# A change to a kernel

A Trainium2 kernel in Tile. Each change is traced through the code before it is run; then its result is given, and at the end why.

## The inputs

From the reference program:

~~~python
D_MODEL = 1024
BATCH = 1
SEQ = 512
DEPTH = 2
GRID_W = 64
CTX_LEN = 256
D_CONV = 512
CONV_K = 31
D_SSD = 512
SSD_HEADDIM = 64
SSD_HEADS = D_SSD // SSD_HEADDIM
SSD_GROUPS = 2
SSD_STATE = 128
SSD_CONV_K = 5
SSD_CHUNK = 128
D_BC = SSD_GROUPS * SSD_STATE
D_XBC = D_SSD + 2 * D_BC
D_MIX = D_CONV + D_SSD
D_IN = 2 * D_CONV + D_SSD + D_XBC + 2 * SSD_HEADS
MOE_GROUPS = 4
MOE_PER_GROUP = 4
N_EXPERTS = MOE_GROUPS * MOE_PER_GROUP
MOE_TOPK = 2
EXPERT_FF = 256
RMS_EPS = 1e-6
LN_EPS = 1e-5
kernel_name = "hymba_conformer_ssd_hmoe_prefix_dit"
_drawn_inputs = setup_inputs
def setup_inputs(seed: int = 0) -> dict:
    key = jax.random.key(seed)
    ks = iter(jax.random.split(key, 40))
    f32 = jnp.float32
    def nrm(shape, scale):
        return scale * jax.random.normal(next(ks), shape, f32)
    def gain(shape):
        return 1.0 + nrm(shape, 0.02)
    dt0 = jnp.exp(jax.random.uniform(next(ks), (DEPTH, 2, SSD_HEADS), f32,
                                     math.log(1e-3), math.log(1e-1)))
    return {
        "x": nrm((BATCH, SEQ, D_MODEL), 1.0),
        "c": nrm((BATCH, D_MODEL), 1.0),
        "ctx": nrm((BATCH, CTX_LEN, D_MODEL), 1.0),
        "c_ctx": nrm((D_MODEL,), 1.0),
        "w_ada": nrm((DEPTH, D_MODEL, 6 * D_MODEL), 0.5 * D_MODEL ** -0.5),
        "b_ada": nrm((DEPTH, 6 * D_MODEL), 0.02),
        "g_mix": gain((DEPTH, D_MODEL)),
        "g_ffn": gain((DEPTH, D_MODEL)),
        "w_in": nrm((DEPTH, D_MODEL, D_IN), D_MODEL ** -0.5),
        "conv_w": nrm((DEPTH, CONV_K, D_CONV), CONV_K ** -0.5),
        "conv_b": nrm((DEPTH, D_CONV), 0.02),
        "conv_ln_g": gain((DEPTH, D_CONV)),
        "conv_ln_b": nrm((DEPTH, D_CONV), 0.02),
        "ssd_conv_w": nrm((DEPTH, SSD_CONV_K, D_XBC), SSD_CONV_K ** -0.5),
        "ssd_conv_b": nrm((DEPTH, D_XBC), 0.02),
        "dt_bias": dt0 + jnp.log(-jnp.expm1(-dt0)),
        "a_log": jnp.log(jax.random.uniform(next(ks), (DEPTH, 2, SSD_HEADS), f32, 1.0, 16.0)),
        "d_skip": gain((DEPTH, SSD_HEADS)),
        "ssd_norm_g": gain((DEPTH, D_SSD)),
        "w_out": nrm((DEPTH, D_MIX, D_MODEL), D_MIX ** -0.5),
        "w_router_group": nrm((DEPTH, D_MODEL, MOE_GROUPS), D_MODEL ** -0.5),
        "b_router_group": nrm((DEPTH, MOE_GROUPS), 0.01),
        "w_router_expert": nrm((DEPTH, D_MODEL, N_EXPERTS), D_MODEL ** -0.5),
        "b_router_expert": nrm((DEPTH, N_EXPERTS), 0.01),
        "w_gate": nrm((DEPTH, N_EXPERTS, D_MODEL, EXPERT_FF), D_MODEL ** -0.5),
        "w_up": nrm((DEPTH, N_EXPERTS, D_MODEL, EXPERT_FF), D_MODEL ** -0.5),
        "w_down": nrm((DEPTH, N_EXPERTS, EXPERT_FF, D_MODEL), EXPERT_FF ** -0.5),
        "g_final": gain((D_MODEL,)),
    }
def setup_inputs(seed=0):
    import zlib
    import numpy as np
    out = dict(_drawn_inputs(seed))
    spreads = {}
    factors = {'ctx': 3.786,
     'c_ctx': 3.158,
     'g_mix': 3.989,
     'g_ffn': 3.431,
     'conv_b': 4.487,
     'conv_ln_g': 7.657,
     'conv_ln_b': 6.524,
     'ssd_conv_b': 4.738,
     'd_skip': 64.0,
     'ssd_norm_g': 6.37,
     'b_router_group': 8.0,
     'b_router_expert': 8.0,
     'g_final': 9.855}
    for name, (base, spread) in spreads.items():
        noise = np.random.default_rng([zlib.crc32(name.encode()), seed]).standard_normal(out[name].shape)
        drawn = base * np.exp(spread * noise) if base else spread * noise
        out[name] = jnp.asarray(drawn.astype(out[name].dtype))
    for name, factor in factors.items():
        out[name] = (out[name] * factor).astype(out[name].dtype)
    return out
~~~

## The kernel

This version passes the check below. Parts that the changes do not touch are left out, as marked.

~~~python
from contextlib import ExitStack
import concourse.bass as bass
import concourse.tile as tile
from concourse import mybir
from concourse.bass import ds
from concourse._compat import with_exitstack
F32 = mybir.dt.float32
F32R = mybir.dt.float32r
BF = mybir.dt.bfloat16
I32 = mybir.dt.int32
AF = mybir.ActivationFunctionType
OP = mybir.AluOpType
AX = mybir.AxisListType
PSUM = bass.MemoryType.PSUM
DRAM = bass.MemoryType.DRAM
P = 128
D = 1024
NL, NX = 512, 256
NT = NL + NX
K8 = 8
NE = 16
NH = 8
RMS_EPS = 1e-6
# ... lines 24 to 28 left out
def bcast(src, offset, ap):
    return bass.AP(tensor=src.tensor, offset=src.offset + offset, ap=ap)
# ... lines 31 to 46 left out
def hybrid_kernel(ctx: ExitStack, tc: tile.TileContext, x, c, ctxt, c_ctx, w_ada, b_ada, g_mix, g_ffn,
# ... lines 48 to 52 left out
    V, G, S, T = nc.vector, nc.gpsimd, nc.scalar, nc.tensor
    const = ctx.enter_context(tc.tile_pool(name="const", bufs=1))
    main = ctx.enter_context(tc.tile_pool(name="main", bufs=1))
    sml = ctx.enter_context(tc.tile_pool(name="sml", bufs=2))
    psum = ctx.enter_context(tc.tile_pool(name="psum", bufs=2, space=PSUM))
    dram = ctx.enter_context(tc.tile_pool(name="dram", bufs=1, space=DRAM))
    def mm_tile():
        return psum.tile([P, 1024], F32, name="mm")
    def tp_tile():
        return psum.tile([P, 512], F32, name="tp")
    def sm_tile():
        return psum.tile([P, 512], F32, name="sm")
    def chunk(src, i):
        return src[i * P:(i + 1) * P, :].rearrange("p (s f) -> p s f", s=2)
    def halves(t):
        return t.rearrange("p (s f) -> p s f", s=2)
# ... lines 69 to 80 left out
    X = load_x()
    ones = const.tile([P, P], F32, name="ones")
    V.memset(ones, 1.0)
    inv512 = const.tile([P, P], F32, name="inv512")
    V.memset(inv512, 1.0 / 512.0)
    def tri(name, pat, cm, op, dt=F32):
        t = const.tile([P, P], dt, name=name)
# ... lines 88 to 90 left out
    ident = tri("ident", 1, -1, OP.is_equal)
    LE = tri("LE", 1, -1, OP.is_ge)
    GE = tri("GE", -1, 1, OP.is_ge)
    GT = tri("GT", -1, 1, OP.is_gt)
    LT = tri("LT", 1, -1, OP.is_gt)
    LEm, GEm = [const.tile([P, P], F32, name=n) for n in ("LEm", "GEm")]
    for dst, src in ((LEm, LE), (GEm, GE)):
        V.tensor_scalar(dst, src, src[:, 63:64], None, op0=OP.subtract)
    LTb = const.tile([P, P], BF, name="LTb")
    V.tensor_copy(LTb, LT)
    onesb = const.tile([P, P], BF, name="onesb")
    V.memset(onesb, 1.0)
    sel8 = const.tile([P, 4, 2], F32, name="sel8")
    G.affine_select(out=sel8, in_=ones[:, 0:8].rearrange("p (j s) -> p j s", s=2),
                    pattern=[[-32, 4], [-1, 2]], compare_op=OP.is_equal, fill=0.0, base=0,
                    channel_multiplier=1)
    selsum = const.tile([P, 20], F32, name="selsum")
    tmp4 = startp.tile([P, 4, 20], F32, name="tmp4")
    G.affine_select(out=tmp4, in_=ones[:, 0:80].rearrange("p (j s) -> p j s", s=20),
                    pattern=[[-32, 4], [-1, 20]], compare_op=OP.is_equal, fill=0.0, base=0,
                    channel_multiplier=1)
    V.tensor_reduce(selsum, tmp4.rearrange("p j s -> p s j"), axis=AX.X, op=OP.add)
    iota128 = const.tile([P, P], F32, name="iota128")
    G.iota(iota128, pattern=[[1, P]], base=0, channel_multiplier=0, allow_small_or_imprecise_dtypes=True)
    tokid = const.tile([P, 2, 6], F32, name="tokid")
    G.iota(tokid[:, 0], pattern=[[0, 6]], base=0, channel_multiplier=1, allow_small_or_imprecise_dtypes=True)
    G.iota(tokid[:, 1], pattern=[[1, 6]], base=0, channel_multiplier=0, allow_small_or_imprecise_dtypes=True)
    zrow = const.tile([P, 8], F32, name="zrow")
    V.memset(zrow, 0.0)
    w4 = const.tile([P, 4], F32, name="w4")
    for j in range(4):
        G.memset(w4[:, j:j + 1], float(8 >> j))
    exp0 = const.tile([P, 1], F32, name="exp0")
    S.activation(exp0, zrow[:, 0:1], AF.Exp)
    lg = const.tile([P, 6, 20], F32, name="lg")
    mhalf = const.tile([P, 8], F32, name="mhalf")
    V.memset(mhalf, -0.5)
    def columns(rows, n, name, pool=const):
        ps = sm_tile()
        T.transpose(ps[:, :n], rows, ident[:n, :n])
        t = pool.tile([P, n], F32, name=name)
        V.tensor_copy(t, ps[:, :n])
        return t
    ccol = columns(crow, 16, "ccol", startp)
    csil = startp.tile([P, 16], F32, name="csil")
    S.activation(csil, ccol, AF.Silu)
    cstat = const.tile([P, K8, 16, 2], F32, name="cstat")
    V.tensor_copy(cstat, csil.rearrange("p (s k) -> p k s", s=2)[:, :, None, :].to_broadcast([P, K8, 16, 2]))
    start_stack.close()
# ... lines 140 to 146 stand in the diff
    av = const.tile([P, 2, 16], F32, name="av")
    block0, capv, rowsh = [const.tile([P, 2, 16], F32, name=n) for n in ("block0", "capv", "rowsh")]
    for l in range(2):
        for p, static, b, row, n in places(CAPS[l]):
            j = p + NE - NS if static else p
            G.memset(block0[:, l, j:j + 1], 128.0 * b)
            G.memset(capv[:, l, j:j + 1], float(n))
            G.memset(rowsh[:, l, j:j + 1], float(P * b - row))
    def params():
        prow = main.tile([120, P], F32, name="t4", bufs=8)
        for off, n, src in ((0, 8, conv_b), (8, 8, conv_ln_g), (16, 8, conv_ln_b), (24, 16, ssd_conv_b)):
            nc.sync.dma_start(out=prow[off:off + n, :], in_=src.rearrange("l (k p) -> (l k) p", p=P))
        nc.sync.dma_start(out=prow[40:120, :], in_=ssd_conv_w.rearrange("l t (k p) -> (l t k) p", p=P))
        cwrow = main.tile([124, 2, P], F32, name="t4", bufs=8)
        nc.sync.dma_start(out=cwrow, in_=conv_w.rearrange("l t (k p) -> (t k) l p", p=P))
# ... lines 162 to 169 stand in the diff
        nc.sync.dma_start(out=wr[:, :, :, 4:20].rearrange("p l k e -> p (l k) e"),
                    in_=w_re.rearrange("l (k p) e -> p (l k) e", p=P))
        for rows, dst in ((prow, pcol), (cwrow[:, 0], cwcol[0]), (cwrow[:, 1], cwcol[1])):
            n = dst.shape[1]
            ps = sm_tile()
            T.transpose(ps[:, :n], rows, ident[:n, :n])
            V.tensor_copy(dst, ps[:, :n])
        S.activation(av, alog, AF.Exp)
        V.tensor_scalar(av, av, -1.0, None, op0=OP.mult)
    adad = {}
    adaT = {}
    def ada_steps(l, t):
        bt = main.tile([P, 512], F32, name="ad", bufs=3)
        nc.sync.dma_start(out=bt, in_=bcast(b_ada, l * 6144 + t * 2048, [[512, 4], [0, 32], [1, 512]]))
        gm = None
        if t != 1:
            gm = main.tile([P, 512], F32, name="ad", bufs=3)
# ... lines 187 to 189 left out
            nc.sync.dma_start(out=gm[lo:lo + 64, :], in_=bcast(src, l * D, [[512, 2], [0, 32], [1, 512]]))
            V.tensor_scalar(bt[lo:lo + 64, :], bt[lo:lo + 64, :], 1.0, None, op0=OP.add)
        ps = sm_tile()
        for k in range(K8):
            w = main.tile([P, 2048], F32, name="wraw", bufs=3)
            nc.sync.dma_start(out=w, in_=w_ada[l, k * P:(k + 1) * P, t * 2048:(t + 1) * 2048])
            for j in range(4):
                T.matmul(ps[32 * j:32 * j + 32, :], cstat[:, k].rearrange("p r s -> p (r s)"),
                         w[:, j * 512:(j + 1) * 512], start=(k == 0), stop=(k == K8 - 1))
            if k < K8 - 1:
                yield
        sb = bt
# ... lines 202 to 216 stand in the diff
        yield
    queue = []
    def ada_fill(n):
        while n and queue:
            if next(queue[0], "end") == "end":
                queue.pop(0)
            else:
                n -= 1
    def shift1(l, k, s):
        return adaT[l][:, k % 4, k // 4, s:s + 1]
    def gain1(l, k, s):
        return adaT[l][:, k % 4, 2 + k // 4, s:s + 1]
    def row_bcast(l, *which, tile=None):
        r = main.tile([P, 2, 2, 512], F32, name="wraw", bufs=3) if tile is None else tile
        for i, (t, jj, s) in enumerate(which):
            nc.sync.dma_start(out=r[:, i], in_=bcast(adad[l, t], (64 * jj + s) * 512,
                                                     [[0, P], [32 * 512, 2], [1, 512]]))
        return [r[:, i] for i in range(len(which))]
    def rstd_of(ss, n, width, eps):
        ms = sml.tile([P, 8], F32, name="ms")
        V.tensor_scalar(ms[:, :n], ss[:, :n], 1.0 / width, eps, op0=OP.mult, op1=OP.add)
        r = sml.tile([P, 8], F32, name="rstd")
        G.tensor_tensor(r[:, :n], ms[:, :n], mhalf[:, :n], op=OP.pow)
        return r
    streams = ((0, 4, 0, NL, 0), (4, 6, NL, NT, 1))
    def sumsq(src, ss, i):
        junk = main.tile([P, D], F32, name="t4", bufs=8)
        S.activation(halves(junk), src, AF.Square, accum_out=ss[:, i:i + 1])
    def big(q, dt=F32R):
        ts = (main.tile([P, K8, NL], dt, name=f"HL{q}"), main.tile([P, K8, NX], dt, name=f"HC{q}"))
        return lambda k, a, b: ts[0][:, k, a:b] if a < NL else ts[1][:, k, a - NL:b - NL]
    def modulate(src, n, hi, lo, scale, bias, mode):
        t = main.tile([P, 512], F32, name="ad", bufs=3)
        if mode == 0:
            V.tensor_scalar(t[:, :n], src, scale, bias, op0=OP.mult, op1=OP.add)
        else:
            S.activation(t[:, :n], src, AF.Identity, scale=scale, bias=bias)
        S.copy(hi, t[:, :n])
        (G if mode == 2 else V).tensor_sub(lo, t[:, :n], hi)
    def xcol(X, i, k):
        return X[:, k // 4, i, (k % 4) * P:(k % 4 + 1) * P]
    def norm_in(X, begin):
        ss = sml.tile([P, 8], F32, name="ss")
        for c0, c1, t0, t1, s in streams:
            for i in range(c0, c1):
                sumsq(X[:, :, i, :], ss, i)
            r = rstd_of(ss[:, c0:c1], c1 - c0, D, RMS_EPS)
            for i in range(c0, c1):
                V.tensor_scalar(X[:, :, i, :], X[:, :, i, :], r[:, i - c0:i - c0 + 1], None, op0=OP.mult)
        st = ExitStack()
        raw = st.enter_context(tc.tile_pool(name="rawp", bufs=1)).tile([P, K8, NT], F32, name="raw")
        for c0, c1, t0, t1, s in streams:
            for k in range(K8):
                ps = tp_tile()
                for i in range(c0, c1):
                    T.transpose(ps[:, (i - c0) * P:(i - c0 + 1) * P], xcol(X, i, k), ident)
                (S.copy if k % 2 else V.tensor_copy)(raw[:, k, t0:t1], ps[:, :t1 - t0])
        for _ in ada_steps(0, 0):
# ... lines 275 to 278 left out
        for k in range(K8):
# ... lines 280 to 284 left out
    def norm_pair(h, i0, combine):
        dg = []
        for i in (i0, i0 + 1):
            junk = combine(i)
            ss = sml.tile([P, 8], F32, name="ss")
            S.activation(halves(junk), X[:, :, i, :], AF.Square, accum_out=ss[:, 0:1])
            r = rstd_of(ss, 1, D, RMS_EPS)
            d = main.tile([P, P], F32, name="diag", bufs=2)
            V.tensor_scalar(d, ident, r[:, 0:1], None, op0=OP.mult)
            dg.append(d)
        d0, d1, s = i0 * P, (i0 + 2) * P, i0 // 4
        for k in range(0, K8, 2):
            if i0 == 0:
# ... lines 298 to 300 left out
            else:
                ps = (sm_tile if i0 == 2 and k >= 4 else tp_tile)()
            for j in range(4):
                T.matmul(ps[:, j * P:(j + 1) * P], xcol(X, i0 + j % 2, k + j // 2), dg[j % 2], start=True, stop=True)
            t = main.tile([P, 512], F32, name="ad", bufs=3)
# ... lines 306 to 315 left out
            t = main.tile([P, kper, w], F32, name="wp", bufs=2)
# ... lines 317 to 327 left out
            hi = main.tile([P, kper, t.shape[2]], F32R, name="t4", bufs=8)
            lo = main.tile([P, kper, t.shape[2]], F32R, name="t4", bufs=8)
# ... lines 330 to 333 left out
    def weights(reqs, eng, first=()):
        raw = [load_w(*reqs[0])]
        nxt = None
        for i in range(len(reqs)):
            cur = nxt if nxt is not None else split_w(raw.pop(0), (*first, eng)[0])
            nxt = None
            if i + 1 < len(reqs):
                raw.append(load_w(*reqs[i + 1]))
                nxt = split_w(raw.pop(0), (*first[i + 1:], eng)[0])
            yield cur
    def mm3(dst, k, lh, ll, rh, rl):
        T.matmul(dst, lh, rh, start=(k == 0), stop=False)
        T.matmul(dst, lh, rl, start=False, stop=False)
        T.matmul(dst, ll, rh, start=False, stop=(k == K8 - 1))
# ... lines 348 to 357 left out
    slotc = const.tile([P, 2, 6], I32, name="slotc")
    for l in range(2):
# ... lines 360 to 362 left out
        if l == 0:
            hh, hl = norm_in(X, lambda: first.append(next(stream)))
            queue.extend(ada_steps(*lt) for lt in ((0, 1), (0, 2), (1, 0)))
        else:
            first.append(nxt_first)
            hh, hl = h1 = big(0), big(1)
            for i0 in (0, 2):
                norm_pair(h1, i0, combine)
# ... lines 371 to 380 left out
        def proj_T(wh, wl, full):
            ps = mm_tile()
            for k in range(K8):
# ... lines 384 to 388 left out
        for i in range(4):
            wh, wl = first.pop() if first else next(stream)
            ps = proj_T(wh, wl, not last)
            S.activation(vt[i][:, :ng], ps[:, :ng], AF.Sigmoid)
# ... lines 393 to 402 left out
        def z_chunk(half, i, wh, wl):
# ... lines 404 to 408 left out
            ps = mm_tile() if half else tp_tile()
            for k in range(K8):
                mm3(ps[:, a:n], k, hh(k, i * P, (i + 1) * P), hl(k, i * P, (i + 1) * P),
                    wh(k, a, n), wl(k, a, n))
            if not only_dt:
                S.activation(zs[:, i, half * 256:half * 256 + 256], ps[:, 0:256], AF.Silu)
            if half == 0:
                V.tensor_add(dtr[:, :, i, :], ps[:, 256:272].rearrange("p (d h) -> p d h", d=2),
                             dtb[:, l].rearrange("p (d h) -> p d h", d=2))
        wh, wl = next(stream)
        for i in range(6):
            z_chunk(0, i, wh, wl)
        ada_fill(3)
        nch = 6
# ... lines 423 to 439 stand in the diff
            V.tensor_scalar(hn, hn, 2.0 / d, None, op0=OP.add)
        V.tensor_mul(hn, hn, u)
        V.scalar_tensor_tensor(f96(dts), f96(dtr), 0.0, hn, op0=OP.max, op1=OP.add)
        V.tensor_mul(dA, dts, av[:, l].rearrange("p (d h) -> p d h", d=2)[:, :, None, :].to_broadcast([P, 2, 6, 8]))
        ex = mixp.tile([P, 3, 2, 6, 8], F32, name="ex")
        ncum = mixp.tile([P, 2, 6, 8], F32, name="ncum")
        cumd = dram.tile([96, P], F32, name=f"cumd{l}")
        def decays():
            ps = sm_tile()
            dAf, dAb = dA[:, 0].rearrange("p c h -> p (c h)"), dA[:, 1].rearrange("p c h -> p (c h)")
            for a, b, m, r in ((0, 48, LE, dAf), (48, 96, GE, dAb), (96, 144, GT, dAf), (144, 192, LT, dAb),
                               (192, 288, ones, f96(dA)), (288, 336, LEm, dAf), (336, 384, GEm, dAb)):
                T.matmul(ps[:, a:b], m, r, start=True, stop=True)
            S.activation(ex.rearrange("p q d c h -> p (q d c h)"), ps[:, :288], AF.Exp)
            V.tensor_mul(ex[:, 1], ex[:, 1], dts)
            V.tensor_scalar(f96(ncum), ps[:, 288:384], -1.0, None, op0=OP.mult)
            pt = tp_tile()
            T.transpose(pt[0:96, 0:P], f96(ncum), ident)
            cumT = main.tile([P, 512], F32, name="ad", bufs=3)
            V.tensor_scalar(cumT[0:96, 0:P], pt[0:96, 0:P], -1.0, None, op0=OP.mult)
# ... lines 460 to 466 left out
        def xbc_tile(ct):
# ... lines 468 to 470 left out
            xpt = main.tile([P, 776], F32, name="t4", bufs=8)
            for a, b in ((0, 2), (514, 518), (774, 776)):
                G.memset(xpt[:, a:b], 0.0)
            S.copy(xpt[:, 2:514], ps[:, 0:512])
            n = 512
            if full:
                S.copy(xpt[:, 518:774], ps[:, 512:768])
                n = 772
            xa = main.tile([P, 772], F32, name="t4", bufs=8)
            for tap in range(5):
                col = pcol[:, 40 + (l * 5 + tap) * 8 + ct:41 + (l * 5 + tap) * 8 + ct]
                if tap == 0:
                    V.tensor_scalar(xa[:, :n], xpt[:, 0:n], col, None, op0=OP.mult)
                else:
                    V.scalar_tensor_tensor(xa[:, :n], xpt[:, tap:tap + n], col, xa[:, :n],
                                           op0=OP.mult, op1=OP.add)
            bcol = pcol[:, 24 + l * 8 + ct:25 + l * 8 + ct]
            segs = ((0, 512, 0), (512, 768, 516))[:2 if full else 1]
            for t0, t1, a0 in segs:
# ... lines 490 to 495 left out
                S.activation(dst, xa[:, a0:a0 + t1 - t0], AF.Silu, bias=bcol)
                if ct < 4:
                    pt = tp_tile()
                    nch = (t1 - t0) // P
                    for q in range(nch):
                        T.transpose(pt[:, q * P:(q + 1) * P], dst[:, q * P:(q + 1) * P], ident)
                    c0 = t0 // P
                    S.copy(xs[:, c0:c0 + nch, ct * P:(ct + 1) * P],
                           pt[:, :nch * P].rearrange("p (c f) -> p c f", f=P))
        for n, ct in enumerate(cts[:6]):
# ... lines 506 to 520 left out
        def fill(n):
            for _ in range(n):
# ... lines 523 to 558 left out
        def ln_steps():
# ... lines 560 to 582 left out
            pr = mm_tile()
# ... lines 584 to 594 left out
        sng = main.tile([P, 512], F32, name="ad", bufs=3)
# ... lines 596 to 601 left out
        for c in (4, 5, 0, 3, 1, 2):
            xw = main.tile([P, 2, 512], F32, name="t4", bufs=8)
            G.tensor_mul(v4(xw), hview(xs[:, c, :])[:, None].to_broadcast([P, 2, NH, 64]), both(ex[:, 1], c, 64))
            pt = tp_tile()
# ... lines 606 to 627 left out
        prev = ({5: 4, 0: 5, 1: 0, 2: 1, 3: 2}, {4: 5, 3: 4, 2: 3, 1: 2, 0: 1})
# ... lines 629 to 660 left out
        def inside(c, Y):
# ... lines 662 to 674 left out
            ss = sml.tile([P, 8], F32, name="ss")
            S.activation(yT, Y, AF.Square, accum_out=ss[:, 0:1])
            r = rstd_of(ss, 1, 512.0, RMS_EPS)
            V.scalar_tensor_tensor(Y, Y, r[:, 0:1], sng, op0=OP.mult, op1=OP.mult)
        def turn_y(c, Y):
            pt = tp_tile()
            for f in range(4):
                T.transpose(pt[:, f * P:(f + 1) * P], Y[:, f * P:(f + 1) * P], ident)
            p3 = pt.rearrange("p (f t) -> p f t", f=4)
            ks = slice(4, 8)
            S.copy(mh(ks, c * P, (c + 1) * P), p3)
            V.tensor_sub(ml(ks, c * P, (c + 1) * P), p3, mh(ks, c * P, (c + 1) * P))
        for _ in ln:
# ... lines 688 to 690 left out
        def out_weights(n4):
            raw, hi, lo = [], [], []
            if n4 == 2:
                t2 = main.tile([P, 2, 4, 256], F32R, name="wraw", bufs=3)
            for h in range(2):
                raw.append(main.tile([P, 4, 256], F32, name="wp", bufs=2))
                nc.sync.dma_start(out=raw[h], in_=w_out[l][512 * h:512 * h + 512, 256 * n4:256 * n4 + 256]
                                  .rearrange("(k p) n -> p k n", p=P))
            for h in range(2):
                if n4 == 2:
# ... lines 701 to 703 left out
                else:
                    hi.append(main.tile([P, 4, 256], F32R, name="t4", bufs=8))
                    lo.append(main.tile([P, 4, 256], F32R, name="t4", bufs=8))
                S.copy(hi[h], raw[h])
                (V if n4 == 0 else G).tensor_sub(lo[h], raw[h], hi[h])
            return [(lambda k, a, b, t=t: t[k // 4][:, k % 4, a:b]) for t in (hi, lo)]
        def residual(i):
            src = (chunk(xsave, i) if last else chunk(x[0], i)) if i < 4 else chunk(ctxt[0], i - 4)
            nc.sync.dma_start(out=X1[:, :, i, :], in_=src)
        def out_proj(n4, w, i0):
            wh, wl = w
            cs = slice(256 * (n4 % 2), 256 * (n4 % 2) + 256)
            ps = mm_tile()[:, 0:512]
            for i in range(i0, i0 + 2):
                d = ps[:, (i - i0) * 256:(i - i0 + 1) * 256]
                for k in range(K8):
                    mm3(d, k, mh(k, i * P, (i + 1) * P), ml(k, i * P, (i + 1) * P), wh(k, 0, 256), wl(k, 0, 256))
            t = main.tile([P, 2, 256], F32, name="ad", bufs=3)
            V.tensor_mul(t, ps.rearrange("p (c f) -> p c f", c=2),
                         rows[i0 // 4][:, n4 // 2, None, cs].to_broadcast([P, 2, 256]))
            xc = X1[:, n4 // 2, i0:i0 + 2, cs]
            V.tensor_add(xc, xc, t)
        X1 = xz
        order = tuple(range(ng // P))
        K3 = mixp.tile([P, 3, NH, P], F32, name="v")
        E = ((K3[:, 0], K3[:, 1]), (K3[:, 2], Sc[:, 2:4].rearrange("p a (h q) -> p (a h) q", q=P)))
        def split_conv(cts):
            for ct in cts:
                for t0, t1 in ((0, NL), (NL, NT))[:1 if last else 2]:
                    S.copy(mh(ct, t0, t1), acc[:, ct, t0:t1])
# ... lines 734 to 739 left out
        ws, units, Ys = {}, [], {}
        for c in order:
            Ys[c] = scores(c)
            if c < order[-1]:
                prep(c + 1)
            if units:
                out_proj(*units.pop(0))
# ... lines 747 to 750 left out
            if c < 2 or c == 4:
                ws[min(c, 2)] = out_weights(min(c, 2))
            if c and c % 2 == 0:
                units += [(n4, ws[n4], c - 2) for n4 in range(2)]
        turn_y(c, Ys[c])
        residual(c)
        for n4 in range(2, 4):
            if n4 not in ws:
                ws[n4] = out_weights(n4)
        for u in units + [(n4, ws[n4], c - 1) for n4 in range(2)]:
            out_proj(*u)
        nchk = 4 if last else 6
        ntok = nchk * P
# ... lines 764 to 808 stand in the diff
        items, M_x = places(CAPS[l]), MAXOV[l]
        size = [min(P, n - j) for *_, n in items for j in range(0, n, P)]
        NB, nrow = len(size), sum(size)
        nblk = NB + M_x
        nst = NB * P
        ysl = dram.tile([nrow + 1, D], F32, name=f"ysl{l}")
        nc.sync.dma_start(out=ysl[nrow:nrow + 1, :].rearrange("o (p k) -> (o p) k", p=P), in_=zrow)
        def part(m, q):
            if m % 2 == 0 or q == 0:
# ... lines 818 to 821 left out
                else:
                    gu = [main.tile([P, 2048], F32R, name="wraw", bufs=3) for _ in range(2)]
# ... lines 824 to 826 left out
            return [t[:, 0:2048], t[:, 2048:4096]], [main.tile([P, D], F32R, name="wp", bufs=2) for _ in range(2)]
        def load_piece(e, j):
            t = moep.tile([P, D], F32, name="raw", bufs=6)
# ... lines 830 to 834 left out
            return t
        raw, gu, dn = {}, {}, {}
        raw[0] = [load_piece(0, j) for j in range(6)]
        before = moep.tile([P, 16, 16], F32, name="before")
        G.affine_select(out=before, in_=ones[:, 0:1, None].to_broadcast([P, 16, 16]), pattern=[[1, 16], [-1, 16]],
                        compare_op=OP.is_gt, fill=0.0, base=0, channel_multiplier=0)
# ... lines 841 to 887 stand in the diff
            ms = [(onesb, j) for j in range(c)] + ([(LTb, c)] if c < C else [])
            for j, (m, q) in enumerate(ms):
# ... lines 890 to 900 stand in the diff
        rest = rt("rest", 2, C)
        V.tensor_copy(tv[:, :, :, 2], wts)
        V.tensor_sub(rest, wts, tv[:, :, :, 2])
        V.tensor_copy(tv[:, :, :, 3], rest)
        V.tensor_sub(tv[:, :, :, 4], rest, tv[:, :, :, 3])
        tv = tv.rearrange("p q c v -> p (q c) v")
        TW = rt("TW", 2 * C, NS, 5, dt=BF)
        V.tensor_mul(TW, OH.rearrange("p q c e -> p (q c) e")[:, :, 0:NS, None].to_broadcast([P, 2 * C, NS, 5]),
                     tv[:, :, None, :].to_broadcast([P, 2 * C, NS, 5]))
        def token_weight(pt, n, idx, cw):
            p3 = pt[:, :5 * n].rearrange("p (b v) -> p b v", v=5)
            tid = rt(f"tid{n}", n)
            V.tensor_scalar(tid, p3[:, :, 1], 128.0, None, op0=OP.mult)
            V.tensor_tensor(idx, tid, p3[:, :, 0], op=OP.add)
            V.tensor_reduce(cw, p3[:, :, 2:5], axis=AX.X, op=OP.add)
        Rc = rt("Rc", C + 1, 16)
        V.tensor_copy(Rc, pk[:, :(C + 1) * 16].rearrange("p (c e) -> p c e", e=16))
        R, cnt = Rc[:, :C], Rc[:, C]
        idx0, cw0 = rt("idx0", NS, dt=I32), rt("cw0", NS)
        for e in range(NS):
            RK = main.tile([P, C, P], BF, name="t4", bufs=8)
            V.tensor_tensor(RK, iota128[:, None, :].to_broadcast([P, C, P]),
                            R[:, :, e:e + 1].to_broadcast([P, C, P]), op=OP.is_equal)
            pt = sm_tile()
            for c in range(2 * C):
                T.matmul(pt[:, 0:5], RK[:, c % C, :], TW[:, c, e, :], start=(c == 0), stop=(c == 2 * C - 1))
            token_weight(pt, 1, idx0[:, e:e + 1], cw0[:, e:e + 1])
        def split_load(i, engs, nxt):
# ... lines 929 to 931 left out
            for j, (r, eng) in enumerate(zip(raw.pop(i), engs)):
                hi, lo = [p[0][j // 2][:, j % 2 * D:(j % 2 + 1) * D] if j < 4 else p[1][j % 2] for p in parts]
                S.copy(hi, r)
                eng.tensor_sub(lo, r, hi)
                if nxt is not None:
                    raw[i + 1].append(load_piece(nxt, j))
        def gather(icol, n=P):
            xg = main.tile([P, D], F32, name="t4", bufs=8)
            G.indirect_dma_start(out=xg[:n], out_offset=None, in_=h2d,
                                 in_offset=bass.IndirectOffsetOnAxis(ap=icol[:n], axis=0))
            return xg
        def turned(xg, n=P):
            xg3 = xg.rearrange("t (p k) -> t k p", k=K8)
            for h in range(2):
                pt = tp_tile()
                for k in range(4):
                    T.transpose(pt[:, k * P:k * P + n], xg3[:n, 4 * h + k, :], ident[:n, :n])
                yield slice(4 * h, 4 * h + 4), pt.rearrange("p (k t) -> p k t", k=4)[:, :, :n]
        def turn(xg, n):
            xh, xl = [main.tile([P, K8, P], F32R, name="t4", bufs=8)[:, :, :n] for _ in range(2)]
            for ks, pt in turned(xg, n):
                S.copy(xh[:, ks, :], pt)
                V.tensor_sub(xl[:, ks, :], pt, xh[:, ks, :])
            return xh, xl
        def swiglu(ph, wcol, n=P):
            hid = main.tile([P, 512], F32, name="ad", bufs=3)[:n, 0:256]
            S.activation(hid, ph[:n, 0:256], AF.Silu)
            V.scalar_tensor_tensor(hid, hid, wcol[:n], ph[:n, 256:512], op0=OP.mult, op1=OP.mult)
            return hid
        def up(w, xT, ph, q, n):
            xh, xl = xT
            for k in range(K8):
                fs = slice(k * 256, (k + 1) * 256)
                mm3(ph[:n, q * 256:(q + 1) * 256], k, xh[:, k, :], xl[:, k, :], w[0][q][:, fs], w[1][q][:, fs])
        def turned_hid(hid, n=P):
            pt = sm_tile()
            h3 = hid.rearrange("t (p k) -> t k p", k=2)
            for k in range(2):
                T.transpose(pt[:, k * P:k * P + n], h3[:, k, :], ident[:n, :n])
            return pt[:, 0:256].rearrange("p (k t) -> p k t", k=2)[:, :, :n]
        def turn_hid(hid, n):
            pt = turned_hid(hid, n)
            hT = main.tile([P, 2, 2, P], F32R, name="ad", bufs=3)[:, :, :, :n]
            S.copy(hT[:, 0], pt)
            V.tensor_sub(hT[:, 1], pt, hT[:, 0])
            return hT
        def down(w, hT, b):
            py, n = mm_tile(), size[b]
            for k in range(2):
                for x_, j in ((0, 0), (0, 1), (1, 0)):
                    for h in range(2):
                        T.matmul(py[:n, h * 512:(h + 1) * 512], hT[:, x_, k, :], w[j][k][:, h * 512:(h + 1) * 512],
                                 start=(k == 0 and x_ == 0 and j == 0), stop=(k == 1 and x_ == 1))
            y = main.tile([P, D], F32, name="t4", bufs=8)
# ... lines 986 to 995 left out
        def slot_tokens():
            RK = [main.tile([P, C, P], BF, name="t4", bufs=8) for q in range(2)]
# ... lines 998 to 1000 left out
            BO = main.tile([P, 2 * C, nblk], BF, name="ad", bufs=3)
            V.tensor_tensor(BO, iota128[:, None, :nblk].to_broadcast([P, 2 * C, nblk]),
                            bf.rearrange("p q c -> p (q c)")[:, :, None].to_broadcast([P, 2 * C, nblk]), op=OP.is_equal)
            BV = main.tile([P, 2 * C, nblk, 5], BF, name="t4", bufs=8)
            V.tensor_mul(BV, BO[:, :, :, None].to_broadcast([P, 2 * C, nblk, 5]),
                         tv[:, :, None, :].to_broadcast([P, 2 * C, nblk, 5]))
            pt = mm_tile()
# ... lines 1008 to 1037 left out
        sqPO = main.tile([P, 2, 16, 16], F32, name="ad", bufs=3)
# ... lines 1039 to 1063 left out
        V.tensor_reduce(ninc, sq, axis=AX.X, op=OP.add)
        Dv = rt("Dv", 16)
        V.tensor_scalar(Dv, ninc, 128.0, float(nst), op0=OP.mult, op1=OP.add)
# ... lines 1067 to 1076 left out
        slot, row = rt("slot", 2, C), rt("row", 2, C)
        V.tensor_reduce(slot, OHS, axis=AX.X, op=OP.add)
# ... lines 1079 to 1081 left out
        V.tensor_scalar(bi, sloti, 7, None, op0=OP.arith_shift_right)
        V.tensor_scalar(ri, sloti, 127, None, op0=OP.bitwise_and)
# ... lines 1084 to 1088 left out
        for i, b, new in blocks:
# ... lines 1090 to 1093 left out
            hT = turn_hid(hid, size[b - 1]) if b else None
# ... lines 1095 to 1110 left out
        with tc.For_i(0, nrun) as i:
# ... lines 1112 to 1119 left out
            xT = main.tile([P, K8, P], F32, name="t4", bufs=8)
# ... lines 1121 to 1127 left out
            hT = main.tile([P, 512], F32, name="ad", bufs=3)
# ... lines 1129 to 1134 left out
            y = main.tile([P, D], F32, name="t4", bufs=8)
# ... lines 1136 to 1145 left out
                    t = main.tile([P, D], F32, name="t4", bufs=8)
                    V.tensor_mul(halves(t), halves(py), grow[s])
                    V.tensor_add(X1[:, :, j, :], X1[:, :, j, :], halves(t))
        bufs = []
# ... lines 1150 to 1160 left out
                bufs.extend(main.tile([P, D], F32, name="t4", bufs=8) for j in range(2))
# ... lines 1162 to 1172 left out
        X = X1
    for i in range(4):
        o = combine(i)
        ss = sml.tile([P, 8], F32, name="ss")
# ... lines 1177 to 1206 left out
~~~

## The check

Each version is built for the chip and then run in the instruction-level simulator with its race detector on. The run must end, and the outputs must be finite and agree with the reference within bounds. A version can fail by a data race, a semaphore race, a deadlock, NaN or inf, wrong values, a read of memory that it has not written, or a refusal by the build. The simulator fills memory that was never written with NaN and refuses most reads of bytes that still belong to an earlier tile. Tile gives a tile its slot at its first write; tiles of one tag take their slots in the order in which the code first writes them, while other ready work may be reordered; a deadlock over slots is found when the kernel is built.

## Change 1, to the kernel above

~~~diff
--- before.py
+++ after.py
@@ -140,7 +140,7 @@
     dtb = const.tile([P, 2, 16], F32, name="dtb")
     alog = const.tile([P, 2, 16], F32, name="alog")
     dsk = const.tile([P, 2, 8], F32, name="dsk")
-    rb = const.tile([P, 2, 20], F32, name="rb")
+    rb = const.tile([P, 2, 2, 20], F32, name="rb")
     wr = const.tile([P, 2, K8, 32], F32, name="wr")
     pcol = const.tile([P, 120], F32, name="pcol")
     cwcol = [const.tile([P, 124], F32, name=f"cwcol{l}") for l in range(2)]
@@ -162,8 +162,9 @@
         nc.sync.dma_start(out=dtb.rearrange("p l e -> p (l e)"), in_=bcast(dt_bias, 0, [[0, P], [1, 32]]))
         nc.sync.dma_start(out=alog.rearrange("p l e -> p (l e)"), in_=bcast(a_log, 0, [[0, P], [1, 32]]))
         nc.sync.dma_start(out=dsk.rearrange("p l e -> p (l e)"), in_=bcast(d_skip, 0, [[0, P], [1, 16]]))
-        nc.sync.dma_start(out=rb[:, :, 0:4], in_=bcast(b_rg, 0, [[0, P], [4, 2], [1, 4]]))
-        nc.sync.dma_start(out=rb[:, :, 4:20], in_=bcast(b_re, 0, [[0, P], [16, 2], [1, 16]]))
+        for s in range(2):
+            nc.sync.dma_start(out=rb[:, :, s, 0:4], in_=bcast(b_rg, 0, [[0, P], [4, 2], [1, 4]]))
+            nc.sync.dma_start(out=rb[:, :, s, 4:20], in_=bcast(b_re, 0, [[0, P], [16, 2], [1, 16]]))
         V.memset(wr, 0.0)
         nc.sync.dma_start(out=wr[:, :, :, 0:4].rearrange("p l k e -> p (l k) e"),
                     in_=w_rg.rearrange("l (k p) e -> p (l k) e", p=P))
@@ -202,15 +203,22 @@
         V.tensor_add(sb, ps, bt)
         if gm is not None:
             V.tensor_mul(sb, sb, gm)
-        if t == 0:
+        if t < 2:
             ps = sm_tile()
             for cc in range(4):
                 T.matmul(ps[:, cc * 8:cc * 8 + 8], sb[:, cc * P:(cc + 1) * P],
                          sel8.rearrange("p j s -> p (j s)"), start=True, stop=True)
-            at = const.tile([P, 4, 4, 2], F32, name=f"adaT{l}")
+            at = const.tile([P, 4, 4, 2], F32, name="adaT")
             V.tensor_copy(at.rearrange("p c j s -> p (c j s)"), ps[:, 0:32])
+        if t == 0:
             adaT[l] = at
-        else:
+        if t == 1:
+            for s in range(2):
+                for k in range(K8):
+                    T.matmul(ps[:, 32 + 20 * s:52 + 20 * s], at[:, k % 4, 2 + k // 4, s:s + 1].to_broadcast([P, P]),
+                             wr[:, l, k, 0:20], start=(k == 0), stop=(k == K8 - 1))
+            V.tensor_add(rb[:, l], rb[:, l], ps[:, 32:72].rearrange("p (s e) -> p s e", s=2))
+        if t > 0:
             ad = dram.tile([P, 512], F32, name=f"ada{l}{t}")
             nc.scalar.dma_start(out=ad, in_=sb)
             adad[l, t] = ad
@@ -423,17 +431,15 @@
         dts = mixp.tile([P, 2, 6, 8], F32, name="dts")
         dA = mixp.tile([P, 2, 6, 8], F32, name="dA")
         f96 = lambda t: t.rearrange("p d c h -> p (d c h)")
-        u = sml.tile([P, 96], F32, name="sp_u", bufs=1)
-        den = sml.tile([P, 96], F32, name="sp_d", bufs=1)
+        spt = main.tile([P, 512], F32, name="ad", bufs=3)
+        u, den, s2, hn = [spt[:, 96 * j:96 * j + 96] for j in range(4)]
         V.tensor_scalar(den, f96(dtr), -1.0, None, op0=OP.mult)
         V.tensor_tensor(den, den, f96(dtr), op=OP.min)
         S.activation(u, den, AF.Exp)
         V.tensor_scalar(den, u, 2.0, None, op0=OP.add)
         V.reciprocal(den, den)
         V.tensor_mul(u, u, den)
-        s2 = sml.tile([P, 96], F32, name="sp_s", bufs=1)
         V.tensor_mul(s2, u, u)
-        hn = sml.tile([P, 96], F32, name="sp_h", bufs=1)
         V.tensor_scalar(hn, s2, 2.0 / 17.0, 2.0 / 15.0, op0=OP.mult, op1=OP.add)
         for d in (13, 11, 9, 7, 5, 3, 1):
             V.tensor_mul(hn, hn, s2)
@@ -764,45 +770,67 @@
         h2d = dram.tile([ntok, D], F32, name=f"h2d{l}")
         mods = [row_bcast(l, (2, 0, st[4]), (1, 1, st[4])) for st in act_streams]
         h2s = {}
-        def norm2(i):
-            gr, sr = mods[i // 4]
-            ss = sml.tile([P, 8], F32, name="ss")
-            h2 = main.tile([P, D], F32, name="wp", bufs=2)
-            S.activation(halves(h2), X1[:, :, i, :], AF.Square, accum_out=ss[:, 0:1])
-            r = rstd_of(ss, 1, D, RMS_EPS)
-            V.scalar_tensor_tensor(halves(h2), X1[:, :, i, :], r[:, 0:1], gr, op0=OP.mult, op1=OP.mult)
-            V.tensor_add(halves(h2), halves(h2), sr)
-            nc.scalar.dma_start(out=h2d[i * P:(i + 1) * P, :], in_=h2)
-            h2s[i] = h2
-        def logits(i):
-            hT = [main.tile([P, 4, 256], F32, name="t4", bufs=8) for _ in range(2)]
-            for j in range(2):
-                h2 = h2s.pop(i + j)
-                for h in range(2):
+        class Pair:
+            def __init__(self, i0):
+                self.i0, (self.gr, self.sr) = i0, mods[i0 // 4]
+                self.x = [main.tile([P, D], F32, name="wp", bufs=2) for _ in range(2)]
+                self.ss = sml.tile([P, 2, 3], F32, name="ss3")
+                self.pg = None
+            def scale(self, n):
+                h, f0, f1 = ((0, 0, 512), (1, 0, 256), (1, 256, 512))[n]
+                for j, x in enumerate(self.x):
+                    xc = X1[:, h, self.i0 + j, f0:f1]
+                    V.tensor_mul(halves(x)[:, h, f0:f1], xc, self.gr[:, h, f0:f1])
+                    junk = main.tile([P, 512], F32, name="ad", bufs=3)
+                    S.activation(junk[:, f0:f1], xc, AF.Square, accum_out=self.ss[:, j, n:n + 1])
+            def norm(self):
+                ms = sml.tile([P, 2], F32, name="ms2")
+                V.tensor_reduce(ms, self.ss, axis=AX.X, op=OP.add)
+                self.r = rstd_of(ms, 2, D, RMS_EPS)
+            def store(self):
+                for j, x in enumerate(self.x):
+                    i = self.i0 + j
+                    V.scalar_tensor_tensor(halves(x), halves(x), self.r[:, j:j + 1], self.sr, op0=OP.mult, op1=OP.add)
+                    nc.scalar.dma_start(out=h2d[i * P:(i + 1) * P, :], in_=x)
+            def logits(self, n):
+                if n == 0:
+                    self.pg = sm_tile()
+                if n < 2:
+                    self.hT = main.tile([P, 4, 256], F32, name="t4", bufs=8)
+                for k in ((0, 2), (4,), (6,))[n]:
                     pt = tp_tile()
-                    for k in range(4):
-                        T.transpose(pt[:, k * P:(k + 1) * P], h2[:, (4 * h + k) * P:(4 * h + k + 1) * P], ident)
-                    S.copy(hT[h][:, :, j * P:(j + 1) * P], pt.rearrange("p (k t) -> p k t", k=4))
-            pg = sm_tile()
-            for kk in range(2):
-                for j in range(4):
-                    T.matmul(pg[32 * j:32 * j + 32, 0:256], wr[:, l, kk * 4 + j, :], hT[kk][:, j, :],
-                             start=(kk == 0), stop=(kk == 1))
-            lT = main.tile([P, 512], F32, name="ad", bufs=3)
-            V.tensor_copy(lT[:, 0:256], pg[:, 0:256])
-            pt = tp_tile()
-            for j in range(2):
-                T.matmul(pt[:, j * 20:(j + 1) * 20], lT[:, j * P:(j + 1) * P], selsum, start=True, stop=True)
-            V.tensor_add(lg[:, i:i + 2, :], pt[:, 0:40].rearrange("p (c e) -> p c e", c=2),
-                         rb[:, l, None, :].to_broadcast([P, 2, 20]))
-        pairs = [(i, i + 1) for i in order[::2]]
-        for j, pr in enumerate(pairs):
-            for n4 in range(2, 4):
-                out_proj(n4, ws[n4], pr[0])
-            if j:
-                logits(pairs[j - 1][0])
-            norm2(pr[0])
-            norm2(pr[1])
+                    for q in range(2):
+                        for j, x in enumerate(self.x):
+                            T.transpose(pt[:, (2 * q + j) * P:(2 * q + j + 1) * P], x[:, (k + q) * P:(k + q + 1) * P], ident)
+                    S.copy(self.hT[:, k % 4:k % 4 + 2, :], pt.rearrange("p (k t) -> p k t", k=2))
+                    for j in (k % 4, k % 4 + 1):
+                        T.matmul(self.pg[32 * j:32 * j + 32, 0:256], wr[:, l, k // 4 * 4 + j, :], self.hT[:, j, :],
+                                 start=(k < 4), stop=(k >= 4))
+            def finish(self):
+                lT = main.tile([P, 512], F32, name="ad", bufs=3)
+                S.copy(lT[:, 0:256], self.pg[:, 0:256])
+                pt = tp_tile()
+                for j in range(2):
+                    T.matmul(pt[:, j * 20:(j + 1) * 20], lT[:, j * P:(j + 1) * P], selsum, start=True, stop=True)
+                for j in range(2):
+                    V.scalar_tensor_tensor(lg[:, self.i0 + j, :], pt[:, j * 20:(j + 1) * 20], self.r[:, j:j + 1],
+                                           rb[:, l, self.i0 // 4, :], op0=OP.mult, op1=OP.add)
+        prev = None
+        for i0 in order[::2]:
+            pr = Pair(i0)
+            pr.scale(0)
+            out_proj(2, ws[2], i0)
+            pr.logits(0)
+            pr.scale(1)
+            if prev is not None:
+                prev.logits(2)
+                prev.store()
+                prev.finish()
+            out_proj(3, ws[3], i0)
+            pr.logits(1)
+            pr.scale(2)
+            pr.norm()
+            prev = pr
         mix_stack.close()
         moe_stack = ExitStack()
         moep = moe_stack.enter_context(tc.tile_pool(name=f"moe{l}", bufs=1))
@@ -841,47 +869,49 @@
         if last:
             grow = row_bcast(l, (2, 1, 0), tile=X1[:, :, 4:5, :].rearrange("p h c f -> p c h f"))
             nc.sync.dma_start(out=X1[:, :, 5, :], in_=bcast(g_final, 0, [[0, P], [512, 2], [1, 512]]))
-        logits(pr[0])
+        pr.logits(2)
+        pr.store()
+        pr.finish()
         def rt(name, *shape, dt=F32):
             return moep.tile([P, *shape], dt, name=name)
         C = nchk
         L4, L16 = lg[:, :C, 0:4], lg[:, :C, 4:20]
         w4c = w4[:, None, :].to_broadcast([P, C, 4])
-        def bc4(t, n=4):
-            return t[:, :, None].to_broadcast([P, C, n])
-        def largest(name, vals):
-            m = rt(name, C)
-            V.tensor_reduce(m, vals, axis=AX.X, op=OP.max)
-            return m
-        def first_onehot(name, key):
-            m = largest(name + "m", key)
-            oh = rt(name, C, 4)
-            V.tensor_tensor(oh, key, bc4(m), op=OP.is_equal)
-            return oh
-        ge, egx, key = rt("ge", C, 4), rt("egx", C, 4), rt("key", C, 4)
-        V.tensor_sub(ge, L4, bc4(largest("gmax", L4)))
-        S.activation(egx, ge, AF.Exp)
-        V.scalar_tensor_tensor(key, ge, 0.0, w4c, op0=OP.is_equal, op1=OP.mult)
-        ohg = first_onehot("ohg", key)
-        el16 = rt("el16", C, 4, 4)
-        V.tensor_mul(el16, L16.rearrange("p c (g e) -> p c g e", g=4), ohg[:, :, :, None].to_broadcast([P, C, 4, 4]))
-        el = rt("el", C, 4)
-        V.tensor_reduce(el, el16.rearrange("p c g e -> p c e g"), axis=AX.X, op=OP.add)
-        V.tensor_sub(el, el, bc4(largest("emax", el)))
-        S.activation(el, el, AF.Exp)
-        key1, key2, el2 = rt("key1", C, 4), rt("key2", C, 4), rt("el2", C, 4)
-        V.scalar_tensor_tensor(key1, el, exp0[:, 0:1], w4c, op0=OP.is_ge, op1=OP.mult)
-        oh1 = first_onehot("oh1", key1)
-        V.scalar_tensor_tensor(el2, oh1, -2.0, el, op0=OP.mult, op1=OP.add)
-        v2 = largest("v2", el2)
-        V.tensor_tensor(key2, el2, bc4(v2), op=OP.is_equal)
-        V.tensor_mul(key2, key2, w4c)
-        oh2 = first_onehot("oh2", key2)
+        def bc4(t):
+            return t[:, :, None].to_broadcast([P, C, 4])
+        def largest(out, vals):
+            V.tensor_reduce(out, vals, axis=AX.X, op=OP.max)
+            return out
+        w4e = w4[:, None, :].to_broadcast([P, 4 * C, 4])
+        bce = lambda t: t[:, :, None].to_broadcast([P, 4 * C, 4])
+        gc = lambda t: t.rearrange("p (c g) e -> p c g e", g=4)
+        gmax, emax = rt("gmax", C), rt("emax", C, 4)
+        ge, el = rt("ge", C, 4), rt("el", 4 * C, 4)
+        keyg, key1, key2 = rt("keyg", C, 4), rt("key1", 4 * C, 4), rt("key2", 4 * C, 4)
+        ohg, oh1, oh2 = rt("ohg", C, 4), rt("oh1", 4 * C, 4), rt("oh2", 4 * C, 4)
+        mg, m1, v2, m2 = rt("mg", C), rt("m1", 4 * C), rt("v2", 4 * C), rt("m2", 4 * C)
+        l16 = L16.rearrange("p c (g e) -> p c g e", g=4)
+        largest(gmax, L4)
+        largest(emax, l16)
+        V.tensor_sub(ge, L4, bc4(gmax))
+        V.tensor_sub(gc(el), l16, emax[:, :, :, None].to_broadcast([P, C, 4, 4]))
+        V.scalar_tensor_tensor(keyg, ge, 0.0, w4c, op0=OP.is_ge, op1=OP.mult)
+        V.scalar_tensor_tensor(key1, el, 0.0, w4e, op0=OP.is_ge, op1=OP.mult)
+        largest(m1, key1)
+        largest(mg, keyg)
+        V.tensor_tensor(oh1, key1, bce(m1), op=OP.is_equal)
+        V.tensor_tensor(ohg, keyg, bc4(mg), op=OP.is_equal)
+        V.scalar_tensor_tensor(el, oh1, -1e30, el, op0=OP.mult, op1=OP.add)
+        largest(v2, el)
+        V.tensor_sub(key2, el, bce(v2))
+        V.scalar_tensor_tensor(key2, key2, 0.0, w4e, op0=OP.is_ge, op1=OP.mult)
+        largest(m2, key2)
+        V.tensor_tensor(oh2, key2, bce(m2), op=OP.is_equal)
         OH = rt("OH", 2, C, 16)
         OHs = rt("OHs", C, 16, dt=BF)
         for q, o in enumerate((oh1, oh2)):
             V.tensor_mul(OH[:, q].rearrange("p c (g e) -> p c g e", g=4), ohg[:, :, :, None].to_broadcast([P, C, 4, 4]),
-                         o[:, :, None, :].to_broadcast([P, C, 4, 4]))
+                         gc(o))
         V.tensor_add(OHs, OH[:, 0], OH[:, 1])
         pk = sm_tile()
         for c in range(C + 1):
@@ -890,11 +920,16 @@
                 T.matmul(pk[:, c * 16:(c + 1) * 16], m, OHs[:, q], start=(j == 0), stop=(j == len(ms) - 1))
         wts = rt("wts", 2, C)
         den = rt("den", C)
+        egx, ev, vs = rt("egx", C, 4), rt("ev", C, 4), rt("vs", C)
+        S.activation(egx, ge, AF.Exp)
         V.tensor_reduce(den, egx, axis=AX.X, op=OP.add)
-        V.scalar_tensor_tensor(den, v2, exp0[:, 0:1], den, op0=OP.add, op1=OP.mult)
+        S.activation(ev.rearrange("p c g -> p (c g)"), v2, AF.Exp)
+        V.tensor_mul(ev, ev, ohg)
+        V.tensor_reduce(vs, ev, axis=AX.X, op=OP.add)
+        V.scalar_tensor_tensor(den, vs, exp0[:, 0:1], den, op0=OP.add, op1=OP.mult)
         V.reciprocal(den, den)
         V.tensor_scalar(wts[:, 0], den, exp0[:, 0:1], None, op0=OP.mult)
-        V.tensor_mul(wts[:, 1], v2, den)
+        V.tensor_mul(wts[:, 1], vs, den)
         tv = rt("tv", 2, C, 5, dt=BF)
         for j in range(2):
             V.tensor_copy(tv[:, :, :, j], tokid[:, j, None, :C].to_broadcast([P, 2, C]))
~~~

### Trace

1. The hunks in order.
- `rb` grows from [P,2,20] to [P,2,2,20], with one row per stream.
- `params()` loads both stream rows of `rb`, four DMAs with the old source patterns.
- `ada_steps`: the `sel8` matmuls and the tile `at` now run for `t < 2`. The name changes from `f"adaT{l}"` to `"adaT"` in pool `const` (bufs=1). New matmuls at `t == 1` write `ps[:, 32:72]` (tag `sm`) and are added into `rb[:, l]`.
- Softplus scratch `u, den, s2, hn` moves into one `ad` tile (bufs=3).
- `norm2`/`logits` become class `Pair`: tags `wp` (2), `ad` (3), `t4` (8), `tp`, `sm` (2 each), `ss3`, `ms2`.
- The last pair is finished after `moep` opens. Routing is rewritten over [P,4C,4] tiles.
- The weights use `ev` and `vs` in place of the old `v2`.

2. `rb` loads: `rb[:, :, s, 0:4]` is [P,2,4] against `[[0,P],[4,2],[1,4]]`, and `4:20` is [P,2,16] against `[16,2],[1,16]`. All 80 values per partition are written. Shapes match.

3. Tag `adaT`. `const = tc.tile_pool(name="const", bufs=1)`, and the call `const.tile([P, 4, 4, 2], F32, name="adaT")` gives no `bufs`. All such tiles share one slot. The generator runs are:
- `ada_steps(0, 0)` in `norm_in`: tile A00, kept as `adaT[0]`.
- `queue.extend(... ((0, 1), (0, 2), (1, 0)))`: (0,1) makes A01, (0,2) makes none, (1,0) makes A10, kept as `adaT[1]`.
- (1,1) makes A11 later. `row_bcast(l, ..., (1, 1, st[4]))` reads `adad[1,1]` in layer 1, so that run must exist. The line that queues it is left out.
The first writes go in the order A00, A01, A10, A11, each needing the previous tile released.

4. A00 to A01. Question: does a reader of `adaT[0]` come after the copy into A01? The readers are `shift1`/`gain1`, used in the tail of `norm_in` (lines 275 to 284, left out). `norm_in` returns before `queue.extend` adds (0,1), so every read inside it is traced before A01 exists. No printed line reads `adaT[0]` afterwards.

5. A01 to A10. A01 is read only by the 16 matmuls inside the same `ada_steps` run. These need `wr` (from `params`) and `ps`. The release follows at once, and A10 is made two generators later.

6. A10 to A11. Question: is A11 written before the last read of `adaT[1]`? The readers belong to `norm_pair` in layer 1. The printed loop `for i0 in (0, 2): norm_pair(h1, i0, combine)` covers two pairs. `s = i0 // 4` and `z_chunk` over `range(6)` imply a call with `i0 = 4` somewhere in lines 371 to 402, left out. Each of (1,1)'s `ada_fill` steps yields after each k: 7 yields, and the 8th step reaches the copy into `at`. `z_chunk(0, i, ...)` for i = 4, 5 reads `hh` tokens 512 to 768, so the third `norm_pair` precedes the printed `ada_fill(3)`. The point at which (1,1) is queued, and the `ada_fill` counts ahead of it, are left out. If (1,1) ran during layer 0, its copy would wait on the reads of layer 1, while the update `rb[:, 1]` and the held `sm` slot would wait on it. With `sm` having two slots and `ph` and the `pt` of `turned_hid` needing both at once, that would be a cycle. The printed lines neither show nor exclude this order.

7. New matmuls at `t == 1`. `ps` is one bank, 512 fp32. The `sel8` matmuls write columns 0 to 31 with start. Group s=0 writes columns 32:52 with start at k=0 and ends at k=7. Then s=1 writes 52:72. The Trainium skill, page "PSUM — Partial Sum Buffer", states that a first matmul clears the bits, not the data, over the bank. Group s=0 is closed before s=1 starts, so its sums stay. The stationary operand is `at[...]` broadcast to [P,P] with step 0, fp32 in SBUF; whether the builder accepts a zero step there, the Trainium skill does not say. Index: `at[:, k%4, 2 + k//4, s]` takes row blocks j = 2, 3. The shift is `row_bcast (1, 1, s)`, offset `(64*1 + s)*512`, rows 64 and 96, also j = 2, 3. Feature `(k//4)*512 + (k%4)*128 + p = 128k + p` matches `wr`'s `(k p)`. So `rb[l,s] = b + shift·W`.

8. Softplus: four slices of 96 cover columns 0 to 384 of 512, disjoint. `spt` is last read by the write of `dts`; nothing between its first write and that read needs another `ad` slot.

9. Pair order for i0 = 0. `scale(0)` reads X1 half 0, whose columns come from `n4` 0 and 1, traced before the loop. `out_proj(2)` updates half 1, 0:256, then `scale(1)` reads it. `out_proj(3)` updates 256:512, then `scale(2)`. `logits(0)` transposes x columns 0:512, `logits(1)` 512:768, `logits(2)` 768:1024, each after its scale. `store` overwrites x after `logits(2)` read it. `ss` has all six entries written before `norm`.

10. Tag `wp`, 2 slots. Pair 0 holds both. At i0 = 2, `pr.scale(0)` first writes new x tiles on the Vector engine: `V.tensor_mul(halves(x)[:, h, f0:f1], ...)`. Question: what frees pair 0's x? Its last readers are `prev.logits(2)`, `prev.store()` and the store DMA, traced after `pr.scale(0)`, `pr.logits(0)` and `pr.scale(1)`. Tile may reorder ready work, so the question is whether those readers depend on pair 1. `prev.logits(2)` needs a `tp` tile. `pr.logits(0)` asks for two `tp` tiles earlier in code, and their first writes are transposes of pair 1's x. Tiles of one tag are first written in code order, so the `tp` tile of `prev.logits(2)` waits for those transposes. They wait for `pr.scale(0)`, which waits for a `wp` slot, which waits for the transposes in `prev.logits(2)` that read pair 0's x columns 768:1024. The cycle is closed, with printed lines only. It arises with three pairs in layer 0 and two in layer 1.

11. The rest. `pg` groups lie in separate quadrants, start at k < 4, and two `pg` tiles fit the two `sm` slots. `ss3`, `ms2` and `rstd` have two slots. Routing: `el - 1e30` is finite, `Exp(v2)` has arguments at most 0, and `vs` picks the chosen group's value; `den = (vs + 1)·Σ egx` matches the old form.

12. The forecast rests on step 10: a slot cycle between `wp` and `tp`, certain on every schedule and found at the build. The zero-step stationary operand of step 7 could be refused earlier, during tracing, but nothing shows that. The `adaT` sharing of step 6 could only add a second deadlock. A deadlock is expected.

Verdict before the run: it deadlocks (chance of passing: 4 in 100).

### Result

The version deadlocked.

~~~text
DeadlockException: Deadlock detected!
Tile wp_3569 (needed by I-3572, InstTensorTensor from kernel.py::783) is waiting for a slot of tag 'wp' (without tag= or offset=, a tile's tag is its name) of pool 'main' (bufs=2); all of that tag's slots are held by wp_3411, wp_3412.
Tile mm_3850 (needed by I-3851, InstMatmult from kernel.py::353) is waiting for a slot of tag 'mm' (without tag= or offset=, a tile's tag is its name) of pool 'psum' (bufs=2); all of that tag's slots are held by mm_3673, mm_3755.
If the tiles on a line above must be live at the same time, raise bufs= for their tag or give some of them another tag.
  line 1237, in kernel: with _tile.TileContext(nc, schedule_with_timeline_sim=True) as tc:
~~~

## Trying a fix

Step 10 found this cycle: wp_3569 is the x tile of the second pair, and wp_3411 and wp_3412 are those of the first. The mm line likely follows from it. A repair must trace the previous pair's last readers before `pr.scale(0)`, since two `wp` slots cannot hold two pairs.

~~~diff
--- before.py
+++ after.py
@@ -819,12 +819,12 @@
         for i0 in order[::2]:
             pr = Pair(i0)
-            pr.scale(0)
             out_proj(2, ws[2], i0)
-            pr.logits(0)
-            pr.scale(1)
             if prev is not None:
                 prev.logits(2)
                 prev.store()
                 prev.finish()
+            pr.scale(0)
+            pr.logits(0)
+            pr.scale(1)
             out_proj(3, ws[3], i0)
             pr.logits(1)
~~~

The `tp` tile of `prev.logits(2)` now precedes those of `pr.logits(0)`, so the old x tiles are read and stored without the new pair, and both `wp` slots come free. `scale(0)` reads half 0, which `out_proj(2)` leaves alone, so the values stand. No tile or space is added. The remaining risk is a fault hidden so far, chiefly the shared `adaT` slot of step 6, whose order rests partly on left-out lines. A pass is likelier than not. Chance of passing: 80 in 100.

The patched version passed the check.

The run confirms the new order: the version builds and passes, though it was not run on a chip. The patch cures the cycle. It gives up tracing the old pair's tail behind the new pair's `scale(0)`, `logits(0)` and `scale(1)`. "must trace the previous pair's last readers before `pr.scale(0)`" is too strong: the printed cycle also opens if they stand before `pr.logits(0)`, an order not tried.

## Why change 1 failed

The deciding rule is Tile's, as the check states it: tiles of one tag are first written in code order, while other ready work may be reordered. Reordering therefore could not lift `prev.logits(2)` over the `tp` tiles of `pr.logits(0)`. Before the change the order protected these lines: `logits(pairs[j - 1][0])` stood ahead of the next `norm2`, so the old `wp` tiles were read without the new ones.

On a chip. The build stops while the instructions are being ordered, so no program exists and nothing reaches a chip.

The trace in hindsight. The forecast of a deadlock was right, and step 10 decided it from printed lines. The trace did not foresee the `mm` wait in the message.

Steps 4 and 6 rested on left-out lines. The patched version keeps both the shared `adaT` slot (step 6) and the zero-step stationary operand (step 7), so neither stops the build or the simulator; the check does not run that operand on hardware.

To carry over. When a change delays one iteration's last reads past the next iteration's first writes, count the live tiles of each tag against `bufs`. If the tag is full, check whether the delayed readers wait on work of the new iteration that needs that tag, through data or through a tile of another tag that code order places behind it.
